# A change to a kernel

A Trainium2 kernel in raw Bass. Each change is traced through the code before it is run; then its result is given, and at the end why.

## The inputs

From the reference program:

~~~python
D_MODEL = 1024
BATCH = 1
SEQ = 512
DEPTH = 1
DEC_BATCH = 8
DEC_SEQ = 4
PAST_LEN = 1024
PAGE_SIZE = 128
GLA_HEADS = 4
GLA_DK = 64
GLA_DV = 128
GLA_GATE_RANK = 16
GLA_TAU = 16.0
GLA_CHUNK = 16
GLA_WIDTH = GLA_HEADS * GLA_DV
NSA_HEADS = 8
NSA_KV_GROUPS = 2
NSA_REP = NSA_HEADS // NSA_KV_GROUPS
NSA_DH = 64
NSA_WIDTH = NSA_HEADS * NSA_DH
KV_WIDTH = NSA_KV_GROUPS * NSA_DH
CMP_STRIDE = 16
CMP_LEN = 2 * CMP_STRIDE
SEL_BLOCK = 64
SEL_PER = SEL_BLOCK // CMP_STRIDE
SEL_TOP_N = 16
WINDOW = 512
Q_BLOCK = 64
D_FF = 2816
CONV_W = 3
RMS_EPS = 1e-6
BIG = 1e30
IN_SIZES = (GLA_HEADS * GLA_DK, GLA_HEADS * GLA_DK, GLA_WIDTH, GLA_GATE_RANK, GLA_WIDTH,
            NSA_WIDTH, KV_WIDTH, KV_WIDTH, KV_WIDTH, KV_WIDTH, KV_WIDTH, KV_WIDTH, 3 * NSA_HEADS)
D_IN = sum(IN_SIZES)
kernel_name = "hymba_gla_nsa_convffn_step"
~~~

The reference program's inputs, by name, type and shape:

~~~text
x_prompt: float32 [1, 512, 1024]
x_sample: float32 [8, 4, 1024]
cache_kv: float32 [1, 80, 128, 4, 2, 64]
cache_win: float32 [1, 8, 512, 2, 2, 64]
state_gla: float32 [1, 8, 4, 64, 128]
state_conv: float32 [1, 8, 2, 2816]
page_table: int32 [8, 8]
c_prompt: float32 [1, 1024]
c_sample: float32 [8, 1024]
norm1: float32 [1, 1024]
norm2: float32 [1, 1024]
w_ada: float32 [1, 1024, 6144]
b_ada: float32 [1, 6144]
w_in: float32 [1, 1024, 2856]
w_gla_a: float32 [1, 16, 256]
b_gla_a: float32 [1, 256]
gla_norm: float32 [1, 512]
q_norm: float32 [1, 64]
kc_norm: float32 [1, 64]
ks_norm: float32 [1, 64]
kw_norm: float32 [1, 64]
w_ck: float32 [1, 32, 64, 64]
w_cv: float32 [1, 32, 64, 64]
nsa_norm: float32 [1, 512]
w_out: float32 [1, 1024, 1024]
w_up: float32 [1, 1024, 2816]
w_gate: float32 [1, 1024, 2816]
conv_w: float32 [1, 3, 2816]
conv_b: float32 [1, 2816]
w_down: float32 [1, 2816, 1024]
~~~

## The kernel

This version passes the check below. Parts that the changes do not touch are left out, as marked.

~~~python
import math
from contextlib import ExitStack
import numpy as np
import concourse.bass as bass
from concourse import mybir
F32 = mybir.dt.float32
I32 = mybir.dt.int32
F32R = mybir.dt.float32r
ALU = mybir.AluOpType
ACT = mybir.ActivationFunctionType
AX = mybir.AxisListType
P = 128
# ... lines 13 to 78 left out
def constant_columns():
    at, cols = 0, {}
    for name, width in (("ident", P), ("eps", 1), ("fold", BAND), ("tri", P), ("tri16", P), ("stri", NS), ("stri16", NS),
# ... lines 82 to 90 left out
def constants():
# ... lines 92 to 97 left out
    put("ident", np.eye(P))
# ... lines 99 to 148 left out
def hybrid_layer(nc, A, out, cst):
    scr_gate = nc.dram_tensor("scr_gate", (SPT, G * R, TS, 3, TURNS), F32, kind="Internal").ap()
    with ExitStack() as ctx:
# ... lines 152 to 157 left out
        bank = [twin[n][:, h, :] for n, h in ((0, 0), (0, 1), (1, 0), (1, 1), (2, 0), (3, 0), (3, 1), (2, 1))]
# ... lines 159 to 203 left out
        def among(ap, n):
            return ap.unsqueeze(1).to_broadcast([ap.shape[0], n] + list(ap.shape[1:]))
# ... lines 206 to 208 left out
        ident, eps = const("ident"), const("eps")
# ... lines 210 to 234 left out
        S = at(0, 2, DV)
# ... lines 236 to 355 left out
        dve_steps, act_steps = sem("dve_steps"), sem("act_steps")
        ATT = [(r, br, t, g) for r in range(R) for br in range(2) for t in range(QT) for g in range(G)]
# ... lines 358 to 418 left out
        def unit_home(unit):
            kind, _, (name, j), _, width = unit
# ... lines 421 to 449 left out
        def _(sp):
# ... lines 451 to 470 left out
            for n, item in enumerate(STREAM):
# ... lines 472 to 493 left out
                if n == 6:
                    ones_row = cst[0:1, CC["tri"][0]:CC["tri"][1]]
                    sp.dma_start(gaT[16:17, 0:SEQ].rearrange("p (t n) -> p t n", n=P), among(ones_row, QT)).then_inc(ld_small, 16)
# ... lines 497 to 603 left out
        def _(pool):
# ... lines 605 to 641 left out
                pool.dma_start(scr_gate[b % SPT, :, :, :, b // SPT].rearrange("h t j -> t j h"),
                               gates[b * TS:(b + 1) * TS, QT, :].rearrange("t (j h) -> t j h", j=3)).then_inc(st_gate, 16)
            pool.wait_ge(kv_ok, 1)
            pool.dma_start(kv_p[0, 0].rearrange("(t p) a g d -> p t (a g d)", p=P),
                           z[:, 0:QT, Z_KC:Z_KW]).then_inc(st, 16)
            pool.dma_start(kv_s[0].rearrange("b t a g d -> (b t) (a g d)"), z[0:NS, QT, Z_KC:Z_KW]).then_inc(st, 16)
            pool.dma_start(win_p[0, 0].rearrange("(t p) a g d -> p t (a g d)", p=P),
                           z[:, 0:QT, Z_KW:Z_NG]).then_inc(st, 16)
            for b in range(NB):
                pool.dma_start(win_s[0, b, WIN - TS:WIN].rearrange("t a g d -> t (a g d)"),
                               z[b * TS:(b + 1) * TS, QT, Z_KW:Z_NG]).then_inc(st, 16)
            pool.wait_ge(st_gate, 16 * NB)
            pool.wait_ge(st_gla, 32)
            pool.dma_start(gdec, scr_gate.rearrange("s h t j n -> (s h t) j n")).then_inc(ld_g, 16)
            pool.wait_ge(mx_act, TILES + 2)
            for t in range(TILES):
                m = ROWS[t]
                og = z[0:m, t, 0:512].rearrange("p (h d) -> p h d", d=DV)
                pool.tensor_tensor(og, og, spread(gss[0:m, t, 0:H], DV), ALU.mult).then_inc(hb_ok, 1)
            cache = A["cache_kv"].rearrange("l n p a g d -> (l n) p (a g d)")
            window = A["cache_win"].rearrange("l b (t p) a g d -> (l b) p t (a g d)", p=P)
            def value_pages(b):
                return [pool.value_load(table[0:1, b * PAGES + n:b * PAGES + n + 1],
                                        min_val=0, max_val=A["cache_kv"].shape[1] - 1) for n in range(PAGES)]
            for u in range(TURNS):
                ahead = [value_pages(SPT * u + s) for s in range(3)]
                for s in range(SPT):
                    b = SPT * u + s
                    if s == 3:
                        ahead.append(value_pages(b))
                    pages = ahead[s]
                    if s == 0:
                        if u:
                            pool.wait_ge(v_free, u)
                        else:
                            pool.wait_ge(st, 16 * 12)
                            pool.wait_ge(mx_ok, KD)
                            pool.wait_ge(mgs_ok, 1)
                            pool.wait_ge(dt_out, 7 * (SPT - 1))
                    for n, page in enumerate(pages):
                        pool.dma_start(vpage[s][:, n, :],
                                       cache[bass.ds(page, 1), :, 384:512].rearrange("a p c -> (a p) c")).then_inc(ld_v, 16)
                    pool.dma_start(vwin[s], window[b, :, :, P:2 * P]).then_inc(ld_v, 16)
            def square_sum(n):
                pool.wait_ge(mx_act, TILES + 4 + n)
                pool.tensor_tensor(hacc, hsq[0] if n == 1 else hacc, hsq[n % 2], ALU.add).then_inc(vm_ok, 1)
            for n in range(KD):
                pool.wait_ge(w_high_ok, n + 1)
                pool.tensor_tensor(rounded(w_low[n % 2]), w_raw[n % 2], high_part(w_high[n % 2]), ALU.subtract).then_inc(w_split, 1)
                if n >= 3:
                    if n > 3:
                        pool.wait_ge(vm_ok, NB + n - 3)
                    square_sum(n - 2)
            pool.wait_ge(vm_ok, NB + KD - 3)
            square_sum(KD - 2)
            def up_rest(n):
                for j in range(2):
                    low, high = u_low[n % 2][j], u_high[n % 2][j]
                    pool.wait_ge(u_high_ok, UH + 2 * n + j + 1)
                    pool.tensor_tensor(rounded(low), low, high_part(high), ALU.subtract).then_inc(u_split, 1)
            up_rest(0)
            for s in range(2):
                pool.wait_ge(y_ok[s], H)
            src, dst = per_seq(hT[:, :, SEQ:TOK]), per_seq(feat[:, :, SEQ:TOK])
            pool.tensor_tensor(dst, src, spread(gain[:, :, 1:SEQS], TS), ALU.mult).then_inc(vm_ok, 1)
            pool.wait_ge(mx_act, TILES + 4 + KD)
            pool.wait_ge(vm_ok, NB + KD - 1)
            pool.tensor_tensor(feat[:, :, SEQ:TOK], feat[:, :, SEQ:TOK], among(hrs[:, SEQ:TOK], KD), ALU.mult).then_inc(vm_ok, 1)
            pool.wait_ge(vm_ok, NB + KD)
            pool.tensor_tensor(dst, dst, spread(mod[:, 3 * KD:4 * KD, 1:SEQS], TS), ALU.add).then_inc(vm_ok, 1)
            for n in range(1, FT):
                up_rest(n)
            for n in range(KD):
                for c in range(3):
                    low, high = down_part(n % 2, c)
                    pool.wait_ge(d_high_ok, 3 * n + c + 1)
                    pool.tensor_tensor(rounded(low), low, high_part(high), ALU.subtract).then_inc(d_split, 1)
        @block.tensor
# ... lines 720 to 725 stand in the diff
            pe.wait_ge(cexp_ok, 2)
            flip(bank[1][:, 0:KD * SEQS], cexp, KD * SEQS).then_inc(cT_t, 1)
            def norm_columns(turn, first, last):
                for k in range(first, last):
                    if k == 5 or k == 6:
                        pe.wait_ge(mod_ok, k - 2)
                    if k == 7:
                        pe.wait_ge(*normed(turn, 0))
                    for t in range(QT):
                        ins = flip(norm_bank(k)[:, t * P:(t + 1) * P], xn[:, t, k * P:(k + 1) * P])
                    ins.then_inc(xn_t, 1)
            def norm_transposes(turn):
                pe.wait_ge(xn_ok, TILES * (turn + 1))
                norm_columns(turn, 0, 5)
                for k in range(KD):
                    last = flip(bank[6][:, k * NS:(k + 1) * NS], xn[0:NS, QT, k * P:(k + 1) * P], NS)
                last.then_inc(xn_t, 1)
            def ada_group(m):
                n = STREAM.index(("a", m))
                pe.wait_ge(*loaded(n))
                w = stream_slot(n)[:, 0:KD * 512].rearrange("p (k n) -> p k n", k=KD)
                if m == 4:
                    pe.wait_ge(unit_act, EARLY // 2)
                    pe.wait_ge(unit_dve, EARLY // 2)
                if m >= 2:
                    pe.wait_ge(mod_ok, m - 1)
                for k in range(KD):
                    band = slice((k % 4) * BAND, (k % 4 + 1) * BAND)
                    last = pe.matmul(ada_bank(m)[band, :], cT[:, k, :], w[:, k, :],
                                     start=(k < 4), stop=(k >= 4), skip_group_check=True)
                last.then_inc(ada_out, 1)
            def ada_flip(m):
                pe.wait_ge(ada_row, m + 1)
                for e in range(4):
                    last = pe.matmul(ada_bank(m)[:, e * SEQS:(e + 1) * SEQS], ada_rows(m)[:, e * P:(e + 1) * P],
                                     const("fold")[:, 0:SEQS], start=True, stop=True)
                last.then_inc(ada_t, 1)
            def unit_product(u):
                kind, n, dst, c0, width = UNITS[u]
                pe.wait_ge(*loaded(n))
                item = STREAM[n]
                w = stream_slot(n)[:, 0:KD * item[2]].rearrange("p (k n) -> p k n", k=KD)
                if u >= 4:
                    pe.wait_ge(unit_act if u % 2 == 0 else unit_dve, (u - 4) // 2 + 1 if u < EARLY else u // 2)
                b = unit_bank(u)
                if kind == "t" and dst[1] == QT:
                    r = ROWED.index(n)
                    pe.wait_ge(sr_ok, ROW_NTH[r])
                    last = pe.matmul(b[0:NS, 0:width], const("fold"), row_home(r)[:, 0:width], start=True, stop=True)
                elif kind == "g":
                    pe.wait_ge(sr_ok, BAND_NTH)
                    last = pe.matmul(b[0:width, :], const("fold")[:, 0:width], garow, start=True, stop=True)
                elif kind == "t":
                    i, rows_ = SPLIT.index(n), slice(dst[1] * P, (dst[1] + 1) * P)
                    out_ = b[:, 0:width]
                    def low_weights(stop):
                        pe.wait_ge(u_split, i + 1)
                        for k in range(KD):
                            ins = pe.matmul(out_, rounded(qk[:, k, rows_]), rounded(w_in_raw(n, k)),
                                            start=False, stop=(stop and k == KD - 1))
                        return ins
                    def low_features(stop):
                        for k in range(KD):
                            pe.wait_ge(fl_ok, k + 1)
                            ins = pe.matmul(out_, rounded(feat[:, k, rows_]), rounded(w_in_high(n, k)),
                                            start=False, stop=(stop and k == KD - 1))
                        return ins
                    for k in range(KD):
                        pe.wait_ge(fh_ok, k + 1)
                        pe.wait_ge(u_high_ok, KD // 2 * i + k // 2 + 1)
                        pe.matmul(out_, rounded(qk[:, k, rows_]), rounded(w_in_high(n, k)), start=(k == 0), stop=False)
                    low_features(False)
                    last = low_weights(True)
                elif dst[0] == "gqk":
                    i, cols_ = SPLIT.index(n), slice(c0, c0 + width)
                    for k in range(KD):
                        pe.wait_ge(fh_ok, k + 1)
# ... lines 803 to 901 left out
                              start=True, stop=True)
                last = pe.matmul(bank[6][:, p * NS:(p + 1) * NS], la[0:NS, QT, p * P:(p + 1) * P],
                                 const("stri16", NS), start=True, stop=True)
            last.then_inc(b_out, 1)
            unit_product(EARLY + 2)
            unit_product(EARLY + 3)
            ada_flip(4)
            pe.wait_ge(sr_ok, 6)
            ada_group(5)
            pe.wait_ge(glaq_ok, 1)
            for step in range(2 * QT):
                t, p, u = step // 2, step % 2, step % 2
                pe.wait_ge(keyc_ok, step + 1)
                for c in range(NCH):
                    for hh in range(2):
                        part = slice(hh * DK, (hh + 1) * DK)
                        pe.matmul(bank[4 + hh][:, c * CH:(c + 1) * CH], keyc[u][part, c, :],
                                  qe[part, p, t * P + c * CH:t * P + (c + 1) * CH], start=True, stop=True)
                flip(bank[4][:, 2 * P:3 * P], keyc[u][:, NCH - 1, :]).then_inc(att_out, 1)
                if step == 1:
                    ada_flip(5)
                    ada_group(6)
                if step == 6:
                    ada_flip(6)
                    pe.wait_ge(sr_ok, 7)
                    ada_group(7)
                unit_product(EARLY + 4 + step)
                if step == 4:
                    pe.wait_ge(mod_ok, 6)
                    sample_rows(5)
                pe.wait_ge(att_ok, step + 1)
                if step >= 1:
                    pe.wait_ge(o_ok, step)
                for hh in range(2):
                    part, head = slice(hh * DK, (hh + 1) * DK), 2 * p + hh
                    v = z[:, t, head * DV:(head + 1) * DV]
                    dst = bank[6 + hh][:, 0:P]
                    pe.matmul(dst, att[:, u, hh, :], v, start=True, stop=(t == 0))
                    if t:
                        pe.matmul(dst, qg[part, p, t * P:(t + 1) * P], S[part, p, :], start=False, stop=True)
                for hh in range(2):
                    part, head = slice(hh * DK, (hh + 1) * DK), 2 * p + hh
                    last = pe.matmul(bank[6][part, 2 * P:3 * P], kdT[:, u, part],
                                     z[:, t, head * DV:(head + 1) * DV], start=True, stop=True)
                last.then_inc(o_out, 1)
            for h in range(H):
                p, part = h // 2, slice((h % 2) * DK, (h % 2 + 1) * DK)
                pe.matmul(bank[4 + h % 2][0:NS, p * NS:(p + 1) * NS], kes[part, p, :], qg[part, p, SEQ:TOK],
                          start=True, stop=True)
            pe.wait_ge(o_ok, 2 * QT)
            for p in range(2):
                last = flip(bank[6][0:NS, p * P:(p + 1) * P], kds[:, p, :])
            last.then_inc(sg_out, 1)
            unit_product(EARLY + 12)
            pe.wait_ge(sg_ok, 2)
            pe.wait_ge(ld_s0, 16)
            for p in range(2):
                for hh in range(2):
                    h = 2 * p + hh
                    pe.matmul(bank[4 + hh][:, p * NS:(p + 1) * NS], z[0:NS, QT, h * DV:(h + 1) * DV], attS[:, h, :],
                              start=True, stop=False, skip_group_check=True)
                for b in range(NB):
                    for hh in range(2):
                        part = slice(hh * DK, (hh + 1) * DK)
                        last = pe.matmul(bank[4 + hh][:, p * NS + b * TS:p * NS + (b + 1) * TS], s0[part, b, p, :],
                                         qg[part, p, SEQ + b * TS:SEQ + (b + 1) * TS],
                                         start=False, stop=(b == NB - 1), skip_group_check=True)
            last.then_inc(sg_out, 1)
            unit_product(EARLY + 13)
            ada_flip(7)
            ada_group(8)
            pe.wait_ge(sg_ok, 3)
            for h in range(H):
                last = flip(bank[6][0:NS, h * P:(h + 1) * P], oTs[:, h, :])
            last.then_inc(sg_out, 1)
            unit_product(EARLY + 14)
            for half in range(2):
# ... lines 979 to 984 stand in the diff
                                     vm[half][:, :, h * DV:(h + 1) * DV], start=True, stop=True)
                last.then_inc(sg_out, 1)
            pe.wait_ge(unit_act, 15)
            pe.wait_ge(unit_dve, 14)
            pe.wait_ge(mod_ok, 8)
            for j, (c, b) in enumerate(((Z_KC, 1), (Z_VC, 3))):
                for t in range(QT):
                    last = flip(bank[b][:, t * P:(t + 1) * P], z[:, t, c:c + P])
# ... lines 993 to 998 stand in the diff
                    last = flip(bank[4 + r][:, t * P:(t + 1) * P], qn[t][:, r * P:(r + 1) * P])
                last.then_inc(q_t, 1)
            for r in range(R):
                last = flip(bank[0][:, r * NS:(r + 1) * NS], qn[QT][0:NS, r * P:(r + 1) * P], NS)
            last.then_inc(q_t, 1)
            def compress(dst, kv, keys, first=0, last=CST):
                for j in range(first, last):
                    for g in range(G):
                        part = slice(g * DH, (g + 1) * DH)
                        ins = pe.matmul(dst(g), wp[kv][part, j, :], keys(part, j),
                                        start=(j == 0), stop=(j == CST - 1), skip_group_check=True)
                return ins
            def fold(dst, raw):
                for h in range(2):
                    for g in range(G):
                        ins = pe.matmul(dst(slice(g * DH, (g + 1) * DH)), ident[:, h * DH:(h + 1) * DH], raw(g, h),
                                        start=(h == 0), stop=(h == 1), skip_group_check=True)
                return ins
            pe.wait_ge(kT_ok, 2)
            pe.wait_ge(qT_ok, R)
            def compressed(kv, b):
                for j in range(CST):
                    for g in range(G):
                        part, band_ = slice(g * DH, (g + 1) * DH), slice(j % 4 * BAND, (j % 4 + 1) * BAND)
                        ins = pe.matmul(bank[b + g][band_, 0:P], kT[part, kv, j:j + CST * 31 + 1:CST], wp[kv][part, j, :],
                                        start=(j < 4), stop=(j >= CST - 4), skip_group_check=True)
                ins.then_inc(cmp_pe, 1)
            def selected_columns(c, b):
                for t in range(QT):
                    last = flip(bank[b][:, t * P:(t + 1) * P], z[:, t, c:c + P])
# ... lines 1029 to 1036 stand in the diff
                    last = pe.matmul(bank[4][g * DH:(g + 1) * DH, 0:NCP], praw[:, 0, g, h * DH:(h + 1) * DH],
                                     const("fold")[:, h:h + NCP], start=(h == 0), stop=(h == 1), skip_group_check=True)
            last.then_inc(cmp_pe, 1)
            for g in range(G):
                for h in range(2):
                    for r in range(R):
                        last = pe.matmul(bank[7][r * 32:r * 32 + 32 - h, g * DH:(g + 1) * DH],
                                         const("fold")[:, h:32], praw[:, 1, g, h * DH:(h + 1) * DH],
                                         start=(h == 0), stop=(h == 1), skip_group_check=True)
            last.then_inc(cmp_pe, 1)
            pe.wait_ge(ld_consts, 32)
            pe.wait_ge(cmp_dve, 3)
            pe.matmul(bank[6][:, 0:NCP], const("pair"), ksq[:, 0:NCP], start=True, stop=True).then_inc(cmp_pe, 1)
            pe.wait_ge(kv_ok, 1)
            pe.wait_ge(mod_ok, 9)
            selected_columns(Z_KS, 1)
            selected_columns(Z_KW, 2)
            pe.wait_ge(qT_ok, R + 1)
# ... lines 1055 to 1060 stand in the diff
                    part = slice(g * DH, (g + 1) * DH)
# ... lines 1062 to 1067 stand in the diff
                    last = flip(bank[4 + g][:, t * P:(t + 1) * P], cpt[:, g, t * P:(t + 1) * P])
            last.then_inc(cs_out, 1)
            def block_turns():
                pe.wait_ge(cp_ok, 1)
                for g in range(G):
                    for t in range(QT):
                        last = flip(bank[6 + g][:, t * P:(t + 1) * P], csc[:, t, g * P:(g + 1) * P])
                    last.then_inc(cpt_out, 1)
                pe.wait_ge(cpt_ok, 4)
            def scores(n):
                for u in (2 * n, 2 * n + 1):
                    r, br, t, g = ATT[u]
                    if u >= 4:
                        pe.wait_ge(s_ok, u - 3)
                    pe.matmul(bank[u % 4][:, 0:(t + 1) * P], qT[g * DH:(g + 1) * DH, r, t * P:(t + 1) * P],
                              kT[g * DH:(g + 1) * DH, 2 + br, 0:(t + 1) * P], start=True, stop=True).then_inc(s_out, 1)
            def weights(n):
                for u in (2 * n, 2 * n + 1):
                    t = ATT[u][2]
                    pe.wait_ge(f_ok, u + 1)
                    if u >= 2:
                        pe.wait_ge(*copied(u - 2))
                    for k in range(t + 1):
                        last = flip(bank[4 + u % 2][:, k * P:(k + 1) * P], sc[u % 8][:, k * P:(k + 1) * P])
                    last.then_inc(t_out, 1)
            def block_values(r):
                if r >= 2:
                    pe.wait_ge(osq_ok, r - 1)
                for g in range(G):
                    pe.matmul(bank[6 + r % 2][g * DH:(g + 1) * DH, :], vcr[r * 32:(r + 1) * 32, g * DH:(g + 1) * DH],
                              cpt[r * 32:(r + 1) * 32, g, :], start=True, stop=False, skip_group_check=True)
            def values(r, br):
                u = 16 * r + 8 * br + 7
                pe.wait_ge(ta_ok, copied(u)[1])
                pe.wait_ge(*copied(16 * r + 8 * br + 1))
                v0 = Z_VS if br == 0 else Z_VW
                for k in range(QT):
                    for g in range(G):
                        last = pe.matmul(bank[6 + r % 2][g * DH:(g + 1) * DH, k * P:SEQ],
                                         z[:, k, v0 + g * DH:v0 + (g + 1) * DH],
                                         pt[br][g][:, k * 384 + k * P:k * 384 + SEQ],
                                         start=False, stop=(br == 1 and k == QT - 1), skip_group_check=True)
                last.then_inc(pv_out, 1)
            pe.wait_ge(kT_ok, 5)
            scores(0)
# ... lines 1113 to 1119 stand in the diff
                if n + 2 < NU // 2:
                    scores(n + 2)
                weights(n)
                if n % 8 == 0:
                    block_values(n // 8)
                if n % 4 == 1 and n >= 4:
                    values((n // 4 - 1) // 2, (n // 4 - 1) % 2)
            values(R - 1, 1)
            pe.wait_ge(hb_ok, 1)
            pe.wait_ge(osq_ok, R)
            pe.wait_ge(ta_ok, NU - NU // 4)
            pe.wait_ge(td_ok, NU // 4)
            for r in range(R):
                last = pe.matmul(bank[4][:, :], ones, osq[r], start=(r == 0), stop=(r == R - 1))
            last.then_inc(ss_out, 1)
            pe.wait_ge(ov_ok, R)
            pe.wait_ge(s_ok, NU)
            pe.wait_ge(hb_ok, 1 + G * R + TILES)
            for k, n in enumerate((2, 3, 5, 6)):
                for t in range(QT):
                    last = flip(bank[n][:, t * P:(t + 1) * P], z[:, t, k * P:(k + 1) * P])
                last.then_inc(mg_t, 1)
            pe.wait_ge(mx_ok, 2)
            for k in range(H):
                last = flip(bank[7][:, k * NS:(k + 1) * NS], z[0:NS, QT, k * P:(k + 1) * P], NS)
            last.then_inc(mg_t, 1)
            def piece(p):
                q, w, b = p // 7, p % 7, piece_bank(p)
                slot, h = KEY_SLOT[q], w // 3
                turn = KEY_SLOT[:q + 1].count(slot)
                if slot == 2:
                    pe.wait_ge(ld_k2, 16 * (PAGES + 1))
                elif w == 0:
                    pe.wait_ge(ld_k[slot][0], 64 * turn)
                elif w == 3:
                    pe.wait_ge(ld_k[slot][1], 80 * turn)
                if 4 <= p < PIECES:
                    pe.wait_ge(*kept(p - 4))
                elif p >= PIECES + 2:
                    pe.wait_ge(*kept(p - 2))
                for n in range(4):
                    src = kwin[slot][:, n, :] if w == 6 else key_page(q, h * 4 + n)[:, w % 3 * P:(w % 3 + 1) * P]
                    last = flip(bank[b][:, n * P:(n + 1) * P], src)
                last.then_inc(dt_out, 1)
            def x_flips(k):
                if k in (2, 3):
                    pe.wait_ge(dt_act, TURNED + k - 1)
                if k < KD:
                    for t in range(QT):
                        last = flip(x_turned(k)[:, t * P:(t + 1) * P], xt[:, t, k * P:(k + 1) * P])
                else:
                    for c in range(KD):
                        last = flip(x_turned(k)[:, c * NS:(c + 1) * NS], xst[:, c * P:(c + 1) * P], NS)
                last.then_inc(dt_out, 1)
            def band(s):
                return slice(s * NS, (s + 1) * NS)
            def sample_turn(u, following):
                def pieces(a, b):
                    if following:
                        for v in range(a, b):
                            piece(PIECES * (u + 1) + v)
                queries = [qbd[:, s].rearrange("p g r -> p (g r)") for s in range(SPT)]
                pe.wait_ge(*kept(PIECES * (u + 1) - 1))
                pe.wait_ge(*kept(PIECES * (u + 1) - 2))
                pe.wait_ge(dq_ok, u + 1)
                if u:
                    pe.wait_ge(da_dve, 12 * u)
                else:
                    pe.wait_ge(mx_ok, H)
                    pe.wait_ge(orr_ok, 1)
                    pe.wait_ge(mgs_ok, 1)
                for j in range(2):
                    for s in range(SPT):
                        pe.matmul(wide[band(s), j, :], queries[s], dTs[:, s, j * 512:(j + 1) * 512], start=True, stop=True)
                for s in range(SPT):
                    last = pe.matmul(bank[7][band(s), :], queries[s], dTw[:, s, :], start=True, stop=True)
                last.then_inc(da_pe, 1)
                blocks = [lambda part, j: dTc[0][part, j], lambda part, j: dTc[1][part, j]]
                k_raw = [bank[2 + g][:, 0:256].rearrange("p (s m) -> p s m", s=SPT) for g in range(G)]
                v_raw = [wide[:, g, 0:256].rearrange("p (s m) -> p s m", s=SPT) for g in range(G)]
                compress(lambda g: k_raw[g], 0, blocks[0]).then_inc(da_pe, 1)
                pe.wait_ge(da_dve, u * 12 + 1)
                compress(lambda g: v_raw[g], 1, blocks[1], 0, 4)
                pe.wait_ge(da_dve, u * 12 + 2)
                fold(lambda part: bank[4][part, 0:SPT * NCS].rearrange("p (s n) -> p s n", s=SPT),
                     lambda g, h: draw[0][:, g, :, h:h + NCS]).then_inc(da_pe, 1)
                compress(lambda g: v_raw[g], 1, blocks[1], 4, 10)
                pe.wait_ge(da_dve, u * 12 + 3)
                pe.matmul(bank[2][:, 0:SPT * NCS], const("pair"), dksq.rearrange("p s n -> p (s n)"),
                          start=True, stop=True).then_inc(da_pe, 1)
                compress(lambda g: v_raw[g], 1, blocks[1], 10, CST).then_inc(da_pe, 1)
                if not following:
                    flip(bank[0][:, 0:P], dacc[:, 0:P]).then_inc(mx_t, 1)
                pe.wait_ge(da_dve, u * 12 + 4)
                for s in range(SPT):
                    pe.matmul(bank[4][band(s), 0:NCS], queries[s], dkcn[:, s, :], start=True, stop=True)
                q = qbd.rearrange("p s g r -> p (s g r)")
# ... lines 1217 to 1222 stand in the diff
                     lambda g, h: draw[1][:, g, :, h:h + NCS]).then_inc(da_pe, 1)
                pieces(4, 22)
                if not following:
                    pe.wait_ge(ld_x, 32)
                    x_flips(0)
                    x_flips(1)
                pe.wait_ge(da_dve, u * 12 + 9)
# ... lines 1230 to 1235 stand in the diff
                for k, src in enumerate((dsel[:, PAST:PAST + NS], dwin[:, WIN:WIN + NS], pc)):
                    flip(bank[3][0:src.shape[-1], k * PR:(k + 1) * PR], src, PR)
                pe.wait_ge(da_dve, u * 12 + 10)
                for k in range(4):
                    last = flip(bank[2][:, k * PR:(k + 1) * PR], dwin[:, k * P:(k + 1) * P], PR)
                last.then_inc(da_pe, 1)
                pieces(22, PIECES)
                if not following:
                    x_flips(2)
                pe.wait_ge(da_dve, u * 12 + 11)
                pe.wait_ge(da_act, u * 4 + 4)
                pe.wait_ge(ld_v, (u + 1) * 16 * SPT * (PAGES + 1))
                for k in range(8):
                    for s in range(SPT):
                        pe.matmul(bank[7][band(s), 0:P], dpt[:, k, band(s)], vpage[s][:, k, :],
                                  start=(k == 0), stop=False, skip_group_check=True)
                for s in range(SPT):
                    pe.matmul(bank[7][band(s), 0:P], dpt[0:NS, 12, band(s)], z[0:NS, QT, Z_VS:Z_VS + P],
                              start=False, stop=True, skip_group_check=True)
                for k in range(4):
                    for s in range(SPT):
                        pe.matmul(bank[7][band(s), P:2 * P], dpt[:, 8 + k, band(s)], vwin[s][:, k, :],
                                  start=(k == 0), stop=False, skip_group_check=True)
                for s in range(SPT):
                    pe.matmul(bank[7][band(s), P:2 * P], dpt[0:NS, 13, band(s)], z[0:NS, QT, Z_VW:Z_VW + P],
                              start=False, stop=True, skip_group_check=True)
                for s in range(SPT):
                    last = pe.matmul(bank[7][band(s), 2 * P:3 * P], dpt[0:NCS, 14, band(s)], dvc[:, s, :],
                                     start=True, stop=True, skip_group_check=True)
                last.then_inc(v_free, 1)
            for p in range(PIECES):
                piece(p)
            for u in range(TURNS):
                sample_turn(u, u + 1 < TURNS)
            x_flips(3)
            pe.wait_ge(da_dve, 12 * TURNS)
            flip(bank[2][:, 0:P], dacc[:, P:2 * P]).then_inc(mx_t, 1)
            pe.wait_ge(mxq_ok, 1)
            for r in range(R):
                last = pe.matmul(bank[4][:, 0:NS], ones, sqs[:, r, :], start=(r == 0), stop=(r == R - 1))
            last.then_inc(mx_t, 1)
            for k in range(4, KD + 1):
                x_flips(k)
            def split_product(dst, high, low, x_high, x_low, first, last):
                pe.matmul(dst, rounded(high), rounded(x_high), start=first, stop=False)
                pe.matmul(dst, rounded(high), rounded(x_low), start=False, stop=False)
                return pe.matmul(dst, rounded(low), rounded(x_high), start=False, stop=last)
            def product(first, n, halfway):
                m, s = KD * first + n, n % 2
                if not first:
                    pe.wait_ge(w_split, n + 1)
                    if n < 2:
                        pe.wait_ge(dt_act, TURNED + (KD + 1 if n else 4))
                behind(pe, y_ok[s], H * first + n // 2)
                for half in (slice(0, HALF), slice(HALF, TOK)):
                    if half.start:
                        halfway()
                    for k in range(FT if first else KD):
                        if first and n == 0 and half.start == 0:
                            pe.wait_ge(al_ok, k + 1)
                        if first and half.start == 0 and k % KD == 0:
                            pe.wait_ge(d_split, 3 * n + k // KD + 1)
                        if first:
                            (low, high), x_high, x_low = down_tile(s, k), act_high(k), act[:, k]
                        else:
                            w = slice(k * P, (k + 1) * P)
                            high, low, x_high, x_low = w_high[s][:, w], w_low[s][:, w], qk[:, k], feat[:, k]
                        last = split_product(span[s][:, half], high, low, x_high[:, half], x_low[:, half],
                                             k == 0, k == (FT if first else KD) - 1)
                last.then_inc(y_out, 1)
            def result_flips(n):
                s = n % 2
                pe.wait_ge(y_ok[s], H + n // 2 + 1)
                behind(pe, res_ok[s], 2 * (n // 2))
                for t in range(QT):
                    flip(bank[4 + s][:, t * P:(t + 1) * P], hT[:, n, t * P:(t + 1) * P])
                flip(bank[6 + s][0:NS, 0:P], hT[:, n, SEQ:TOK]).then_inc(yt_out, 1)
            def tail_flips(a, b):
                for f in range(a, b):
                    if f == 4 * QT:
                        pe.wait_ge(ut_ok, 2)
                    last = flip(bank[4 + (f // 4) % 4][0:18, (f % 4) * P:(f % 4 + 1) * P], utail[:, f, :])
                    if f % 4 == 3 or f == FT - 1:
                        last.then_inc(ut_t, 1)
            pe.wait_ge(fl_ok, FH + 9)
            for n in range(KD):
                product(0, n, lambda: None)
            ada_group(10)
            for src, ready, at_least in ((hacc, vm_ok, NB + KD - 2), (hsq[1], mx_act, TILES + 3 + KD)):
                pe.wait_ge(ready, at_least)
                for half in (slice(0, HALF), slice(HALF, TOK)):
                    last = pe.matmul(span[2][:, half], ones, src[:, half], start=(src is hacc), stop=(src is not hacc),
                                     skip_group_check=True)
            last.then_inc(ss_out, 1)
# ... lines 1330 to 1335 stand in the diff
                    w = slice(k * P, (k + 1) * P)
                    for part, first in ((u_high, k == 0), (u_low, False)):
                        pe.matmul(span[j][:, half], rounded(part[0][j][:, w]), rounded(qk[:, k, half]),
                                  start=first, stop=False, skip_group_check=True)
            def opening_low(k):
                for j in range(2):
                    w = slice(k * P, (k + 1) * P)
                    for half in halves:
                        last = pe.matmul(span[j][:, half], rounded(u_high[0][j][:, w]), rounded(feat[:, k, half]),
                                         start=False, stop=(k == KD - 1), skip_group_check=True)
                    if k == KD - 1:
                        last.then_inc(u_out, 1)
            pe.wait_ge(u_split, US + 2)
            for k in range(2):
                pe.wait_ge(fh_ok, FH + 9 + k + 1)
                opening_high(k, halves[0])
            pe.wait_ge(fh_ok, FH + 9 + 3)
            for k in range(2):
                opening_high(k, halves[1])
            for k in range(2, KD):
                pe.wait_ge(fh_ok, FH + 9 + k + 2)
                for half in halves:
                    opening_high(k, half)
            for k in range(KD):
                pe.wait_ge(fl_ok, FH + 9 + k + 2)
                opening_low(k)
            pe.wait_ge(mod_ok, 12)
            for n in range(1, FT):
                s = n % 2
                behind(pe, a_ok[s], n // 2)
                for j in range(2):
                    pe.wait_ge(u_split, US + 2 * n + j + 1)
                    for half in halves:
                        for k in range(KD):
                            w = slice(k * P, (k + 1) * P)
                            last = split_product(span[2 * s + j][:, half], u_high[s][j][:, w], u_low[s][j][:, w],
                                                 qk[:, k, half], feat[:, k, half], k == 0, k == KD - 1)
                    last.then_inc(u_out, 1)
            pe.wait_ge(a_ok[0], FT // 2)
            def tails():
                pe.wait_ge(a_ok[1], FT // 2)
                pe.wait_ge(gel_ok, FT)
                tail_flips(0, 4 * QT)
            product(1, 0, tails)
            tail_flips(4 * QT, FT)
            pe.wait_ge(ut_ok, 6)
            for n in range(1, KD):
                product(1, n, lambda: result_flips(n - 1))
            result_flips(KD - 1)
        @block.scalar
        def _(act_eng):
            a = act_eng
            steps = Steps(a, act_steps)
            def root(dst, src, scale):
                steps.link(a.activation(dst, src, ACT.Ln, bias=eps[0:src.shape[0]], scale=scale))
                return a.activation(dst, dst, ACT.Exp, scale=-0.5)
            a.wait_ge(ld_cond, 32)
            a.activation(cexp, cond, ACT.Exp, scale=-1.0).then_inc(cexp_ok, 1)
            a.wait_ge(ld_const, 16)
            def norm_roots(turn):
                for t in range(TILES):
                    m = ROWS[t]
                    steps.link(a.activation(junk[0:m], x[0:m, t, :], ACT.Square, accum_out=nss[0:m, t:t + 1]))
                root(nss[:, :], nss[:, :], 1.0 / D).then_inc(rstd_ok, 1)
            def norm(turn):
                first = 3 * KD * turn
                a.wait_ge(feat_ok, 6 * turn + 1)
                for k in range(1, KD, 2):
                    a.wait_ge(xn_t, 9 * turn + k + 1 + (k > 4))
                    a.activation(feat[:, k, 0:SEQ], norm_bank(k)[:, :], ACT.Identity, bias=mod[:, first + k, 0:1],
                                 scale=gain[:, k, 0:1]).then_inc(fe_ok, 1)
            a.wait_ge(ld_x0, 32)
            a.wait_ge(init_ok, 1)
            norm_roots(0)
            norm(0)
            def unit_out_of_bank(n):
                home = unit_home(UNITS[n])
                a.wait_ge(unit_out, n + 1)
# ... lines 1414 to 1595 left out
            def sample_turn(u, following):
                def pieces(lo, hi):
                    if following:
# ... lines 1599 to 1606 left out
                if not following:
# ... lines 1608 to 1701 left out
        def _(v):
# ... lines 1703 to 1825 left out
            def chunk_keys(step):
                t, p, u = step // 2, step % 2, step % 2
                v.wait_ge(dec_ok, step + 1)
                v.tensor_tensor(keyc[u], decay[u], among(gqk[:, 2 + p, t * P:(t + 1) * P], NCH),
# ... lines 1830 to 1860 left out
            for hh in range(2):
                last = v.tensor_tensor(attS[:, hh::2, :], bank[4 + hh][0:NS, 0:2 * NS].rearrange("p (h n) -> p h n", h=2),
                                       among(const("stri", NS), 2), ALU.mult)
# ... lines 1864 to 1928 left out
            for j in range(2):
                for t in range(QT):
                    v.tensor_tensor(prompt[j][:, t], prompt[j][:, t], among(kgain[:, j, :], G), ALU.mult)
                last = v.tensor_tensor(sample[j], sample[j], among(kgain[0:NS, j, :], G), ALU.mult)
# ... lines 1933 to 1961 left out
            def block_weights():
# ... lines 1963 to 1965 left out
                steps.mark(v.tensor_tensor(opening, opening, among(const("cmask")[:, 0:32], G * R), ALU.mult))
# ... lines 1967 to 1981 left out
            def gated(n):
                r, br, t, _ = ATT[2 * n]
# ... lines 1984 to 2045 left out
            def sample_turn(u, following):
# ... lines 2047 to 2060 left out
                if not following:
# ... lines 2062 to 2073 left out
                if following:
# ... lines 2075 to 2132 left out
            v.tensor_tensor(feat[:, H:KD, SEQ:TOK], feat[:, H:KD, SEQ:TOK], among(ors, R), ALU.mult).then_inc(mx_ok, 2)
# ... lines 2134 to 2218 left out
~~~

## The check

Each version is built for the chip and then run in the instruction-level simulator with its race detector on. The run must end, and the outputs must be finite and agree with the reference within bounds. A version can fail by a data race, a semaphore race, a deadlock, NaN or inf, wrong values, a read of memory that it has not written, or a refusal by the build. The simulator fills memory that was never written with NaN and refuses most reads of bytes that still belong to an earlier tile.

## Change 1, to the kernel above

~~~diff
--- before.py
+++ after.py
@@ -720,6 +720,9 @@
         def _(pe):
             def flip(dst, src, n=P):
                 return pe.transpose(dst, src, ident[0:n, 0:n])
+            def keep_busy(b, n):
+                for _ in range(n):
+                    pe.matmul(bank[b][:, 0:2 * P].rearrange("p (a b) -> p a b", a=2), ident, among(ident, 2), start=True, stop=True)
             pe.wait_ge(ld_const, 16)
             pe.wait_ge(ld_rows, 16 * 10)
             flip(bank[0][:, 0:74], rows, 74).then_inc(cols_t, 1)
@@ -979,6 +982,7 @@
                 pe.wait_ge(vm_ok, NB // 2 * (half + 1))
                 if half:
                     pe.wait_ge(sg_ok, 4)
+                    keep_busy(6, 2)
                 for h in range(H):
                     p, part = h // 2, slice((h % 2) * DK, (h % 2 + 1) * DK)
                     last = pe.matmul(bank[4 + 2 * half + p][part, :], kdsT[:, p, part],
@@ -993,6 +997,7 @@
                 last.then_inc(k_t, 1)
             ada_flip(8)
             pe.wait_ge(gla_over, 1)
+            keep_busy(4, 2)
             pe.wait_ge(qn_ok, TILES)
             for r in range(R):
                 for t in range(QT):
@@ -1029,8 +1034,10 @@
                 last.then_inc(k_t, 1)
             pe.wait_ge(ld_wv, 64)
             compressed(1, 6)
+            keep_busy(4, 2)
             pe.wait_ge(ld_wk, 64)
             compressed(0, 4)
+            keep_busy(3, 1)
             pe.wait_ge(cmp_dve, 2)
             for h in range(2):
                 for g in range(G):
@@ -1055,6 +1062,7 @@
             for j, c in enumerate((Z_KS, Z_KW)):
                 last = flip(bank[0][:, j * NS:(j + 1) * NS], z[0:NS, QT, c:c + P], NS)
             last.then_inc(k_t, 1)
+            keep_busy(3, 4)
             pe.wait_ge(cmp_dve, 4)
             for r in range(R):
                 for g in range(G):
@@ -1062,6 +1070,7 @@
                     last = pe.matmul(bank[4 + g][r * 32:(r + 1) * 32, :], kcn[part, :], qT[part, r, 0:SEQ],
                                      start=True, stop=True, skip_group_check=True)
             last.then_inc(cs_out, 1)
+            keep_busy(3, 2)
             pe.wait_ge(cpt_ok, 2)
             for g in range(G):
                 for t in range(QT):
@@ -1113,7 +1122,9 @@
             scores(1)
             pe.wait_ge(cmp_dve, 5)
             ada_group(9)
+            keep_busy(5, 4)
             ada_flip(9)
+            keep_busy(5, 4)
             pe.wait_ge(mod_ok, 10)
             block_turns()
             for n in range(NU // 2):
@@ -1217,6 +1228,8 @@
                 pe.matmul(bank[4][0:PR, 64:96], q, kT[:, 2, SEQ:TOK], start=True, stop=True)
                 pe.matmul(bank[4][0:PR, 96:128], q, kT[:, 3, SEQ:TOK], start=True, stop=True).then_inc(da_pe, 1)
                 pieces(0, 4)
+                if not following:
+                    keep_busy(1, 3)
                 pe.wait_ge(da_dve, u * 12 + 7)
                 pe.matmul(bank[4][0:PR, 128:128 + NCS], const("group", PR), pc, start=True, stop=True).then_inc(da_pe, 1)
                 fold(lambda part: bank[3][part, 0:SPT * NCS].rearrange("p (s n) -> p s n", s=SPT),
@@ -1230,6 +1243,7 @@
                 for s in range(SPT):
                     last = flip(bank[2][0:NCS, s * P:(s + 1) * P], dvT[:, s, :])
                 last.then_inc(da_pe, 1)
+                keep_busy(5, 3)
                 pe.wait_ge(da_act, u * 4 + 3)
                 for k in range(8):
                     flip(wide[:, k // 4, (k % 4) * PR:(k % 4 + 1) * PR], dsel[:, k * P:(k + 1) * P], PR)
@@ -1330,6 +1344,7 @@
             ada_group(11)
             ada_flip(10)
             ada_flip(11)
+            keep_busy(0, 6)
             halves = [slice(0, HALF), slice(HALF, TOK)]
             def opening_high(k, half):
                 for j in range(2):
~~~

### Trace

1. Hunks in order.
 - `keep_busy(b, n)` is defined: n matmuls of `ident` by `among(ident, 2)` into columns 0:256 of bank b, on all 128 partitions, with no semaphore.
 - `keep_busy(6, 2)`: at `half` 1, after `sg_ok` 4.
 - `keep_busy(4, 2)`: between `gla_over` and `qn_ok`.
 - `keep_busy(4, 2)` before `ld_wk`, and `keep_busy(3, 1)` before `cmp_dve` 2.
 - `keep_busy(3, 4)` before `cmp_dve` 4, and `keep_busy(3, 2)` before `cpt_ok` 2.
 - `keep_busy(5, 4)` on each side of `ada_flip(9)`, both before `block_turns()`.
 - `keep_busy(1, 3)` in the last sample turn; `keep_busy(5, 3)` in each turn.
 - `keep_busy(0, 6)` before the opening products.

2. Legality. The output viewed as [128, 2, 128] fills 256 fp32 columns, 1 KiB of a 2 KiB bank. The moving operand is [128, 2, 128] with a repeated dimension, and the stationary operand is 128x128. The Trainium skill allows one bank and 512 columns per matmul. `ident` lies in SBUF and is loaded before `pe.wait_ge(ld_const, 16)` passes. The operands are legal.

3. Does a dummy write disturb accumulation? Each call uses `start=True`, which by the Trainium skill's PSUM page clears the bank's written bits on the quadrants it writes. A group still open in that bank would lose its sum. Each site therefore needs a bank with no open group and no unfinished reader.

4. Bank 6 at `half` 1. The next products write `bank[4 + 2 * half + p][part, :]`, that is banks 6 and 7, after the same `pe.wait_ge(sg_ok, 4)`. The dummy enters bank 6 under the guard the real products use, and they start afresh. Closed by `sg_ok` 4.

5. Bank 4 after `gla_over`. The next use is the query flips into `bank[4 + r]`, r = 0 to 3. The remaining wait is `qn_ok`, TILES, whose name fits the flips' source `qn`. The increment of `gla_over` is left out. No printed line gives bank 4 another reader here, so nothing fails on the page.

6. Bank 4 before `compressed(0, 4)`. The query flips' copies end by `pe.wait_ge(qT_ok, R)`, and `compressed(1, 6)` uses only banks 6 and 7. `compressed(0, 4)` starts each 32-partition band with `start=(j < 4)`, so the dummy's bits are cleared per quadrant. Safe.

7. Bank 3. Its last contents are the `Z_VC` flips, j = 1 of the `k_t` loop, and `pe.wait_ge(kT_ok, 2)` covers both copies. Could `ada_bank(8)` be bank 3? The `Z_KC` and `Z_VC` flips write banks 1 and 3 between `ada_group(8)` and `ada_flip(8)`, and `ada_flip(8)` then writes group 8's bank with no `kT_ok` wait, so group 8 cannot live there. The next bank 3 writer is `scores(0)`, u = 3, on the same engine. All three calls close.

8. Bank 5 around `ada_flip(9)`: who used it last? `bank[4 + g][r * 32:(r + 1) * 32, :]` took compressed scores, `cpt_ok` 2 followed, and then `flip(bank[4 + g][:, t * P:(t + 1) * P], cpt[:, g, t * P:(t + 1) * P])` refilled bank 5 for g = 1, all 512 columns, ending in `cs_out`. Some engine must read that result.

9. Which wait shows that reader finished? PE then runs `pe.wait_ge(kT_ok, 5)`, `scores(0)` and `scores(1)`; for u = 0 to 3 there is no `s_ok` wait. Next come `pe.wait_ge(cmp_dve, 5)`, `ada_group(9)` and the dummy. `kT_ok` 5 concerns key copies whose flips precede the scores. `cpt_ok` 2 precedes the refill.

10. Could `cmp_dve` 5 cover it? Its neighbours are 2 (before `praw` is used), 3 (before `ksq`) and 4 (before `kcn`). The remaining product of that stage is the value fold into bank 7, which ends as `vcr` for `block_values`. On that count 5 most naturally marks bank 7 copied out, needed before `block_turns` writes `bank[6 + g]`. Its increment is left out.

11. `cp_ok` is the printed wait belonging to the refill's result: `block_turns` waits `cp_ok` 1 and then flips `csc`. It comes after both `keep_busy(5, 4)` calls. In the earlier code the next bank 5 write was in `weights(0)`, u = 1, behind `cp_ok`, `cpt_ok` 4 and `f_ok` 2. The dummies pull a bank 5 write ahead of all three. `ada_flip(9)` waits `ada_row` 10, which might order the second call but not the first.

12. Could group 9 itself be in bank 5? `ada_bank` is left out. If it were, the dummy would overwrite rows still being read, so that reading does not rescue the site.

13. Bank 1, last turn. Banks 2 to 4 and 7 are named in the turn; `wide` must be 5 and 6, since k_raw is written into 2 and 3 straight after the `wide` scores and `bank[0]` takes a flip of `dacc`. Pieces then alternate over 0 and 1, and the turn opens with `kept` for its last two. `x_flips` come later. Closed.

14. Bank 5 in the turn. It held v_raw, whose copy is `draw[1]`; the second fold reads `draw[1]` after `da_dve` u*12+7 (7, then 19). That copy must therefore be over, and the dummy precedes the `dsel` flips. Closed.

15. Bank 0, six calls. It last held product n = 6. The sum of `hacc` waits `vm_ok` NB + 6, which includes the square of n = 6, itself made from the product. `ada_bank(10)` cannot be 0, because `ada_group(10)` follows product 7 at once; `ada_bank(11)` cannot be either, because the opening precedes `mod_ok` 12. Safe.

16. Weighing. Every site but one has a printed guard or a harmless reading. At `keep_busy(5, 4)` a write enters a bank whose flipped scores have a reader, and no printed wait ties that reader to PE before `cp_ok`. The escape is that the unseen `cmp_dve` 5 implies the read. The forecast is a data race on bank 5, held with moderate confidence.

Verdict before the run: it fails with a data race (chance of passing: 47 in 100).

### Result

The version failed with a data race.

~~~text
PsumBankConflict: PSUM bank conflict (core 0): PE WRITE(bank56) and the earlier DVE READ(bank56) both use PSUM bank 6, partitions 0-31, and nothing orders them: the earlier instruction is DVE instruction #221 and engine PE is only synchronized with DVE instructions through #219.
Prior Instruction I-11178 : DVE TensorTensor out=[dt.float32@room_set+12256:[[19120, 128], [256, 4], [1, 128]]] in=[dt.float32@bank56_set:[[1024, 128], [1, 512]], dt.float32@cs_set+1129:[[4097, 128], [256, 4], [1, 128]]] op=AluOpType.add  update:S[dve_steps]++1
Current Instruction I-4467 :  PE Matmult out=[dt.float32@bank56_set:[[1024, 128], [1, 256]]] in=[dt.float32@cs_set:[[4097, 128], [0, 2], [1, 128]], dt.float32@cs_set:[[4097, 128], [1, 128]]] start_tensor_calc=True stop_tensor_calc=True tile_size=(128, 128) tile_position=(0, 0) 
~~~

## Trying a fix

Steps 8 to 11 found this fault. `bank56` at offset 0 is `bank[5]`, called PSUM bank 6 in the message. DVE #221 reads its flipped scores, while PE is synchronized only through #219. `keep_busy(5, 4)` after `ada_group(9)` needs a bank that is already free.

~~~diff
--- before.py
+++ after.py
@@ -1122,9 +1122,9 @@
             scores(1)
             pe.wait_ge(cmp_dve, 5)
+            keep_busy(6, 4)
             ada_group(9)
-            keep_busy(5, 4)
             ada_flip(9)
-            keep_busy(5, 4)
             pe.wait_ge(mod_ok, 10)
+            keep_busy(6, 4)
             block_turns()
             for n in range(NU // 2):
~~~

Bank 6 last held the `ksq` product, whose reader is likely over by `cmp_dve` 4, since `kcn` depends on it. The first call now precedes `ada_group(9)` and the second follows `mod_ok` 10, so neither can harm group 9, whichever bank it has. `block_turns` rewrites bank 6 on the same engine. No wait is added, so no deadlock arises. The remaining risk is an unseen reader of bank 6 or a later hidden fault. Chance of passing: 85 in 100.

The patched version passed the check.

The pass confirms that moving both calls off `bank[5]` closes the race; it was not run on a chip. It cures the fault without a new wait. That `cmp_dve` 4 covers the reader of the `ksq` product remains a guess at left-out lines. Given up is the filling before `ada_flip(9)` and before the `mod_ok` 10 wait. Neither move was tested alone. Another place to mend is after `pe.wait_ge(cp_ok, 1)` in `block_turns`, where `bank[5]` could stay if `cp_ok` covers both reads of the flipped scores; its increment is left out and this was not run.

## Why change 1 failed

The rule is the Trainium skill's: guard PSUM by bank and quadrant. It measures a TensorE write against a VectorE read there as `PSUM_COLLISION` with wrong data, and a dummy landing before the read destroys the scores, so a chip is exposed too (not run). Before the change, the bank's next write, in `weights(0)`, stood behind `cp_ok`.

The trace in hindsight. The forecast was right. Steps 8, 9 and 11 decided it: a refilled `bank[5]`, its reader, and `cp_ok` printed only after the dummies.

A false step: step 7, "The next bank 3 writer is `scores(0)`, u = 3". `scores(0)` runs u = 0 and 1; u = 3 belongs to `scores(1)`. Its conclusion stands. Step 15's "six calls" is a miscount: `keep_busy(0, 6)` is one call of six matmuls.

Step 10 left open whether `cmp_dve` 5 covers the read; the run answers no. Its guess that 5 marks bank 7 stays unproved. Step 12's open question has an answer: group 9 is not in `bank[5]`. Its products come before both dummy calls and would have met the same unordered read, yet the kernel passed before the change.

Steps 4, 5, 7, 13 and 15 leaned on left-out increments or bank maps. The patched version keeps all nine other calls, so the simulator found no fault in them.

To carry over. When a dummy matmul is added to keep TensorE busy, find the last result put in its bank and check that a wait covering that result's reader comes before the dummy, not merely before the bank's next real write.
